# A change to a kernel

A Trainium2 kernel in raw Bass. Each change is traced through the code before it is run; then its result is given, and at the end why.

## The inputs

From the reference program:

~~~python
D_MODEL = 1024
BATCH = 1
SEQ = 1024
DEPTH = 1
DEC_BATCH = 8
DEC_SEQ = 1
PAST_LEN = 8192
PAGE_SIZE = 128
MIX_WIDTH = D_MODEL
SB_WIDTH = MIX_WIDTH // 2
SSM_WIDTH = MIX_WIDTH - SB_WIDTH
SB_HEAD_DIM = 64
SB_HEADS = SB_WIDTH // SB_HEAD_DIM
SB_BIAS_INIT = -8.0
SSM_GROUP = 16
SSM_GROUPS = SSM_WIDTH // SSM_GROUP
SSM_STATE = 64
D_FF = 2816
N_MEM = 256
X_HEADS = 4
X_HEAD_DIM = D_MODEL // X_HEADS
Q_BLOCK = 128
EPS = 1e-6
DT_MIN = 0.001
DT_MAX = 0.1
A_RE_CLIP = -1e-4
kernel_name = 'hymba_stickbreak_s5_macaron_step'
F32 = jnp.float32
~~~

The reference program's inputs, by name, type and shape:

~~~text
x_prompt: float32 [1, 1024, 1024]
x_sample: float32 [8, 1, 1024]
cache_k: float32 [1, 640, 128, 8, 64]
cache_v: float32 [1, 640, 128, 8, 64]
state_ssm_re: float32 [1, 8, 32, 64]
state_ssm_im: float32 [1, 8, 32, 64]
cache_mem_k: float32 [1, 8, 256, 4, 256]
cache_mem_v: float32 [1, 8, 256, 4, 256]
page_table: int32 [8, 64]
mem_prompt: float32 [1, 256, 1024]
g_ffn1: float32 [1, 1024]
w_ffn1_gate: float32 [1, 1024, 2816]
w_ffn1_up: float32 [1, 1024, 2816]
w_ffn1_down: float32 [1, 2816, 1024]
g_mix: float32 [1, 1024]
w_in: float32 [1, 1024, 2048]
sb_bias: float32 [1, 8]
ssm_a_re: float32 [1, 32, 64]
ssm_a_im: float32 [1, 32, 64]
ssm_log_dt: float32 [1, 32]
ssm_b_re: float32 [1, 32, 64, 16]
ssm_b_im: float32 [1, 32, 64, 16]
ssm_c_re: float32 [1, 32, 16, 64]
ssm_c_im: float32 [1, 32, 16, 64]
ssm_d: float32 [1, 512]
w_glu: float32 [1, 512, 512]
b_glu: float32 [1, 512]
g_sb_out: float32 [1, 512]
g_ssm_out: float32 [1, 512]
w_out: float32 [1, 1024, 1024]
g_xattn: float32 [1, 1024]
g_mem: float32 [1, 1024]
w_xq: float32 [1, 1024, 1024]
w_xk: float32 [1, 1024, 1024]
w_xv: float32 [1, 1024, 1024]
w_xo: float32 [1, 1024, 1024]
g_ffn2: float32 [1, 1024]
w_ffn2_gate: float32 [1, 1024, 2816]
w_ffn2_up: float32 [1, 1024, 2816]
w_ffn2_down: float32 [1, 2816, 1024]
g_final: float32 [1024]
~~~

## The kernel

This version passes the check below. Parts that the changes do not touch are left out, as marked.

~~~python
import math
from contextlib import ExitStack
import concourse.bass as bass
from concourse import mybir
from concourse.alu_op_type import AluOpType as ALU
F32 = mybir.dt.float32
F32R = mybir.dt.float32r
I32 = mybir.dt.int32
ACT = mybir.ActivationFunctionType
AX = mybir.AxisListType
ds = bass.ds
P = 128
EPS = 1e-6
KD = 8
NP = 1024
NS = 8
NT = NP + NS
# ... lines 18 to 22 left out
ALL_TILES = [(0, 344), (344, 344), (688, 344)]
# ... lines 24 to 40 left out
    def load(self, eng, n, c, src, shape=None):
# ... lines 42 to 53 left out
    def hi(self, act, n, c, turn, free=None, used=None):
        s = self.slot(n, c)
        act.wait_ge(self.landed[s], 16 * (n // self.ring + 1 if isinstance(n, int) else turn))
        if free is not None:
            act.wait_ge(free, used)
        act.activation(self.k.whi[c % W_RING][:, 0:self.width], self.slots[s][:, 0:self.width], ACT.Copy).then_inc(self.hi_done, 1)
    def lo(self, dve, n, c):
        dve.wait_ge(self.hi_done, n + 1)
        dve.tensor_tensor(self.k.wlo[c % W_RING][:, 0:self.width], self.slots[self.slot(n, c)][:, 0:self.width],
                          self.k.whi[c % W_RING][:, 0:self.width].bitcast(F32), ALU.subtract).then_inc(self.lo_done, 1)
# ... lines 64 to 81 left out
    def __init__(self, k, name, tiles, src, gain, hi, lo, square=None, acc=None, root=None, mean=None, banks=(), blocks=KD,
                 first=1):
# ... lines 84 to 93 left out
    def hi(self, act, m):
        t, k, t0, n = self.at(m)
        act.activation(self.hi_[:, k, t0:t0 + n], self.src(k, t0, n), ACT.Copy, scale=self.gain(k)).then_inc(self.hi_done, 1)
    def lo(self, v, m):
        t, k, t0, n = self.at(m)
        v.wait_ge(self.hi_done, m + 1)
        v.scalar_tensor_tensor(out=self.lo_[:, k, t0:t0 + n], in0=self.src(k, t0, n), scalar=self.gain(k),
                               in1=self.hi_[:, k, t0:t0 + n].bitcast(F32), op0=ALU.mult, op1=ALU.subtract).then_inc(self.lo_done, 1)
# ... lines 102 to 104 left out
        t0, n = self.tiles[t]
# ... lines 106 to 121 left out
    def sums(self, pe, t):
        n = self.tiles[t][1]
        pe.wait_ge(self.added, (t + 1) * (self.blocks - 1))
        if t >= len(self.banks):
            pe.wait_ge(self.averaged, t - len(self.banks) + 1)
        pe.matmul(self.k.ps[self.banks[t % len(self.banks)]][:, 0:n], self.k.ones[:, :], self.acc[:, t, 0:n],
                  start=True, stop=True).then_inc(self.summed, 1)
    def roots(self, act, t):
        t0, n = self.tiles[t]
        act.wait_ge(self.summed, t + 1)
        act.activation(self.mean_[:, t, 0:n], self.k.ps[self.banks[t % len(self.banks)]][:, 0:n], ACT.Copy, scale=1.0 / (self.blocks * P),
                       bias=EPS).then_inc(self.averaged, 1)
        act.wait_ge(self.averaged, t + 1)
        act.activation(self.root[:, t0:t0 + n], self.mean_[:, t, 0:n], ACT.Abs_reciprocal_sqrt).then_inc(self.rooted, 1)
    def invert(self, v, t):
        t0, n = self.tiles[t]
# ... lines 138 to 146 left out
        t0, n = self.tiles[t]
# ... lines 148 to 156 left out
        self.flat = acc[:, :, :].rearrange("p t n -> p (t n)")
        self.scaled = k.place("y_T", [P, KD, NT], 0)
        self.rows = k.place("y_rows", [P, 9, D], 32.25)
        self.mean, self.root, self.step = (k.at(f"y_{n}", [P, 9]) for n in ("mean", "root", "step"))
# ... lines 161 to 167 left out
        t0, n = self.tiles[t]
# ... lines 169 to 174 left out
        t0, n = self.tiles[t]
# ... lines 176 to 186 left out
    def sums(self, pe, g):
        b, m, p = self.GROUPS[g]
        pe.wait_ge(self.added, self.TILES_BEFORE[g] * (KD - 1))
        if 0 < g < 3:
            pe.wait_ge(self.averaged, g)
        for j in range(b, b + m):
            i = pe.matmul(self.k.ps[self.SUM_BANK[g]][0:p, j:j + 1], self.flat[:, j * P:j * P + p], self.k.ones[:, 0:1], start=True, stop=True)
        i.then_inc(self.summed, 1)
    def roots(self, act, g):
        b, m, p = self.GROUPS[g]
        act.wait_ge(self.summed, g + 1)
        act.activation(self.mean[0:p, b:b + m], self.k.ps[self.SUM_BANK[g]][0:p, b:b + m], ACT.Copy, scale=1.0 / D, bias=EPS).then_inc(self.averaged, 1)
        act.wait_ge(self.averaged, g + 1)
        act.activation(self.root[0:p, b:b + m], self.mean[0:p, b:b + m], ACT.Abs_reciprocal_sqrt).then_inc(self.rooted, 1)
# ... lines 201 to 213 left out
        for half in range(2):
# ... lines 215 to 265 left out
    def __init__(self, k, name, count, src, hi, lo, tiles, banks, blocks=KD, late=None, more=(), operand=None):
# ... lines 267 to 272 left out
    def bank(self, c, t):
        return self.banks[(c * len(self.tiles) + t) % len(self.banks)]
# ... lines 275 to 280 left out
    def sp(self, sp):
        self.units(sp, lambda n, c, turn: self.w.load(sp, n, c, self.src(n, c, turn - 1), self.blocks))
# ... lines 283 to 287 left out
        T = len(self.tiles)
        def hi(n, c, turn):
            self.w.hi(act, n, c, turn, self.summed, n * T + T)
# ... lines 291 to 304 left out
        at = (0, 6, 12) if self.late.count() > 15 else (0, 3, 6)
        return at.index(m) if m in at else None
# ... lines 307 to 335 left out
        T = len(self.tiles)
# ... lines 337 to 351 left out
        T = len(self.tiles)
# ... lines 353 to 386 left out
        b, at = divmod(t, self.PERIOD)
# ... lines 388 to 396 left out
        b, at = divmod(t - self.VALUES - (self.PERIOD - 1), self.PERIOD)
# ... lines 398 to 406 left out
class Decode:
# ... lines 408 to 410 left out
    VR = 8
# ... lines 412 to 438 left out
        self.sums = k.sem(f"{name}_sums")
# ... lines 440 to 443 left out
        self.v_used = k.sem(f"{name}_v_used")
# ... lines 445 to 516 left out
        last = 8 * (self.PAGES - 1)
# ... lines 518 to 528 left out
    def own_heads(self, v, b):
        v.wait_ge(self.v_used, (b + 1) * 16)
        v.wait_ge(self.logw, 2 * min(b + 2, Timetable.SCORED_HERE))
        if b == 0:
            v.wait_ge(self.consts, 11)
        v.tensor_tensor(self.own[:, :], self.k.ps[6][:, :], self.mask[:, :], ALU.mult).then_inc(self.own_done, 1)
# ... lines 535 to 555 left out
    def store(self, act, b):
        act.wait_ge(self.columns_done, b + 1)
        act.activation(self.k.osT[:, :, b:b + 1], self.k.ps[6][:, 0:4].rearrange("p (k a) -> p k a", a=1),
                       ACT.Copy).then_inc(self.stored, 1)
# ... lines 560 to 570 left out
        b, quad = divmod(n, 16)
# ... lines 572 to 581 left out
    def columns(self, pe, b):
        pe.wait_ge(self.own_done, b + 1)
        for j in range(4):
            i = pe.matmul(self.k.ps[6][:, j:j + 1], self.own[:, j * P:(j + 1) * P], self.k.ones[:, 0:1],
                          start=True, stop=True)
        i.then_inc(self.columns_done, 1)
# ... lines 588 to 596 left out
        at = lambda name, shape, kb: k.nc.alloc_sbuf_tensor_at(name, shape, F32, offset=k.x_offset + kb * 1024)
# ... lines 598 to 632 left out
class LastWeights:
    PAGES = 64
    BANK = 7
    def __init__(self, k, z):
        at = lambda name, shape, kb: k.nc.alloc_sbuf_tensor_at(name, shape, F32, offset=k.x_offset + int(kb * 1024))
# ... lines 638 to 669 left out
        self.sums, self.later, self.within, self.logw = (self.k.sem(f"lastw_{s}") for s in ("sums", "later", "within", "logw"))
# ... lines 671 to 673 left out
        last = 8 * (self.PAGES - 1)
        bank = self.k.ps[self.BANK]
# ... lines 676 to 690 left out
class Values:
    VR = 16
    FIRST = Timetable.WEIGHED_HERE
    COUNT = NS - FIRST
# ... lines 695 to 698 left out
        self.pages_in, self.weights_in, self.consts, self.v_used, self.own_done, self.columns_done, self.stored, self.exped = (
            k.sem(f"late_v_{s}") for s in ("pages_in", "weights_in", "consts", "used", "own_done", "columns", "stored", "exped"))
# ... lines 701 to 703 left out
    def load_weights(self, sp):
        sp.wait_ge(self.k.weights_kept, 16)
        sp.dma_start(self.w[0][:, :], self.k.ws_dram[0]).then_inc(self.weights_in, 16)
    def last_weights(self, act):
        act.activation(self.w[1][:, :], self.w[1][:, :], ACT.Exp).then_inc(self.exped, 1)
    FIRST_PAGES = range(VR)
    OTHERS = range(VR, COUNT * 64)
# ... lines 711 to 722 left out
    def load(self, eng, parity, pages):
        for n in pages[parity::2]:
            if n >= self.VR:
                eng.wait_ge(self.v_used, n // 4 - self.VR // 4 + 1)
            page = eng.value_load(self.pages[0:1, n:n + 1], min_val=0, max_val=639)
            eng.dma_start(self.vt[:, n % self.VR], self.values[:, ds(page, 1), :]).then_inc(self.v_in[n % self.VR], 16)
    def weigh(self, pe, n):
        b, quad = divmod(n, 16)
# ... lines 731 to 740 left out
    def own_heads(self, v, b):
        v.wait_ge(self.consts, 9)
        v.wait_ge(self.v_used, (b + 1) * 16)
        v.tensor_tensor(self.own[:, b], self.k.ps[self.BANKS[b]], self.mask[:, :], ALU.mult).then_inc(self.own_done, 1)
    def columns(self, pe, b):
        pe.wait_ge(self.own_done, b + 1)
        for j in range(4):
            i = pe.matmul(self.k.ps[self.BANKS[b]][:, j:j + 1], self.own[:, b, j * P:(j + 1) * P], self.k.ones[:, 0:1],
                          start=True, stop=True)
        i.then_inc(self.columns_done, 1)
    def store(self, act, b):
        act.wait_ge(self.columns_done, b + 1)
        act.activation(self.k.osT[:, :, self.FIRST + b:self.FIRST + b + 1],
                       self.k.ps[self.BANKS[b]][:, 0:4].rearrange("p (k a) -> p k a", a=1), ACT.Copy).then_inc(self.stored, 1)
class Kernel:
# ... lines 756 to 760 left out
    def sem(self, name):
        return self.nc.alloc_semaphore(name=name)
    def at(self, name, shape, dt=F32):
# ... lines 764 to 769 left out
    def persistent(self):
# ... lines 771 to 783 left out
        self.psum = self.ctx.enter_context(nc.psum_tensor("banks", [P, 8 * 512], F32))
        self.ps = [self.psum[:, b * 512:(b + 1) * 512] for b in range(8)]
        self.arena = self.cursor
        self.ssm_angle, self.ssm_ck, self.ssm_gt, self.ssm_rot, self.ssm_states = 13, 60, 66, 210, 28
# ... lines 788 to 790 left out
        self.rot_dram = [scratch(f"rot{i}_scratch", [P, 2048]) for i in range(2)]
# ... lines 792 to 802 left out
        columns = lambda name: self.a[name].rearrange("(k p) n -> p k n", p=P)
# ... lines 804 to 815 left out
    def samples_ahead(self):
        nc, a, o, ps, place = self.nc, self.a, self.o, self.ps, self.place
        CH, RING, NFF, FB = 256, 5, FF // 256, FF // P
        T, L, C, G = 16, 8, 16, 32
# ... lines 820 to 824 left out
        scaled = place("a_scaled", [P, 2, 512], 104)
        ac = place("a_ac", [P, 4, 512], 120)
        gT = place("a_gT", [P, FB, 32], 128)
# ... lines 828 to 842 left out
        ck = [place(f"a_ck{i}", [P, T, L + 1, C], 9 * i) for i in range(2)]
# ... lines 844 to 849 left out
        rot = [place(f"a_rot{i}", [P, T, P], 8 * i, ring=True) for i in range(2)]
        half = [place(f"a_half{i}", [P, T * P // 2], 16 + 4 * i, ring=True) for i in range(2)]
# ... lines 852 to 855 left out
        m8 = smalls[:, 288:304]
        s0 = smalls[:, 304:560]
# ... lines 858 to 880 left out
        at = {item: n for n, item in enumerate(order)}
        bank_of = lambda item: ps[5 + at[item] % 2]
        groups_of = lambda i: slice(i // 2 * 8 + i % 2, i // 2 * 8 + 8, 2)
# ... lines 884 to 894 left out
        with nc.Block() as block:
# ... lines 896 to 966 left out
                def take(item, *moves):
                    act.wait_ge(q["turned"], at[item] + 1)
                    for out, in_ in moves:
                        ins = act.activation(out, in_, ACT.Copy)
                    ins.then_inc(q["taken"], 1)
# ... lines 972 to 1023 left out
                def hi(m):
                    t, k = divmod(m, KD)
                    act.wait_ge(q["p_scaled"], m + 1)
                    if m == 0:
                        act.wait_ge(q["stored_ck"], 32)
                        act.wait_ge(q["stored_kernels"], 48)
                    act.activation(self.hhi[:, k, t * 512:(t + 1) * 512], scaled[:, m % 2], ACT.Copy).then_inc(q["p_hi"], 1)
# ... lines 1031 to 1050 left out
            def _(v):
                n_v = [0]
                def step(ins):
                    n_v[0] += 1
                    ins.then_inc(q["v"], 1)
                    v.wait_ge(q["v"], n_v[0])
                def tt(out, x, y, op):
                    step(v.tensor_tensor(out, x, y, op))
# ... lines 1059 to 1121 left out
                def outputs():
                    v.wait_ge(q["taken"], at["c", 1] + 1)
                    cmul(ck[0][:, :, :, :], ck[1][:, :, :, :], by_step(pw[:, 0], L + 1), by_step(pw[:, 1], L + 1),
                         by_state(craw[0], L + 1), by_state(craw[1], L + 1), full(tmp[0], L + 1), full(tmp[1], L + 1), minus_im=True)
                    assert n_v[0] == self.ssm_ck, n_v[0]
# ... lines 1127 to 1240 left out
            def _(pe):
                mm = pe.matmul
# ... lines 1243 to 1247 left out
                def sums(j):
                    pe.wait_ge(q["squared"], j + 1)
                    for k in range(KD):
                        i = mm(SUMS, self.ones[:, :], sq[:, k * NS:(k + 1) * NS], start=k == 0, stop=k == KD - 1)
                    i.then_inc(q["sums"], 1)
# ... lines 1253 to 1282 left out
                for c in range(NFF):
# ... lines 1284 to 1303 left out
                    for i_ in KERNELS(c):
# ... lines 1305 to 1307 left out
                        for m in range(4):
                            t_, e = i_ // 2 * 4 + m, i_ % 2
# ... lines 1310 to 1363 left out
    def ffn1(self):
# ... lines 1365 to 1367 left out
        T, N, GROUPS, DOWNS, DR = 2, NP, FF // 256, 2 * KD, 2
# ... lines 1369 to 1371 left out
        ghi = self.at(f"{name}_ghi", [P, 2, N], F32R)
        glo = self.at(f"{name}_glo", [P, 2, N], F32R)
        sg = self.at(f"{name}_silu", [P, T, 512])
        gt = self.at(f"{name}_g", [P, T, 512])
        GATE, UP = (0, 1), (2, 3)
# ... lines 1377 to 1395 left out
        def weight_unit(n):
            kind, i, f = units[n]
# ... lines 1398 to 1404 left out
        def freed(n):
            kind, i, f = units[n - 3]
# ... lines 1407 to 1410 left out
        with nc.Block() as block:
            @block.sync
            def _(sp):
                def load(n):
                    if n < len(units):
                        src, parts = weight_unit(n)
                        w.load(sp, n, n % 6, src, parts)
# ... lines 1418 to 1441 left out
            def _(act):
# ... lines 1443 to 1445 left out
                def hi(n):
                    w.hi(act, n, n % 6, n // 2 + 1, *(freed(n) if n >= 3 else (None, None)))
# ... lines 1448 to 1547 left out
            def _(pe):
                pe.sem_inc(down_ps, 1)
                def unit_tile(kind, i, f, t):
# ... lines 1551 to 1555 left out
                    bank = (UP if is_up else GATE)[t]
# ... lines 1557 to 1612 left out
    def seven_operands(self, name):
        H, KH = NT // 2, KD // 2
        block = KH * H * 4 / 1024
        where = {"b11": (4, 5), "t2": (6, 7), "t3": (0, 1), "t4": (2, 12), "b21": (3, 8), "t1": (9, 13), "b22": (10, 11)}
        hi = [self.place(f"{name}_{x}_hi", [P, KH, H], block * h, F32R) for x, (h, _) in where.items()]
        lo = [self.place(f"{name}_{x}_lo", [P, KH, H], block * l, F32R) for x, (_, l) in where.items()]
        sums = {x: self.place(f"{name}_{x}", [P, KH, H], block * (16 if x == "t3" else l)) for x, (_, l) in where.items()}
        return hi, lo, [sums[x] for x in where], self.place(f"{name}_acc", [P, 3, 344], 14 * block)
    def seven_ahead(self, proj, gain):
        tiles = ALL_TILES
        H, KH = NT // 2, KD // 2
        B11, T2, T3, T4, _, T1, _ = range(7)
        hi, lo, total, acc = self.seven = self.seven_operands("ffn2")
# ... lines 1626 to 1678 left out
    def ffn_by_seven(self, name, gate, up, down, gain):
        a, ps = self.a, self.ps
        tiles = ALL_TILES
        T, N = len(tiles), NT
        GROUPS = FF // 256
        TILES_DOWN = KD * T
        H, S, KH = NT // 2, NT // 4, KD // 2
# ... lines 1686 to 1690 left out
        ghi = self.at(f"{name}_ghi", [P, 2, N], F32R)
        glo = self.at(f"{name}_glo", [P, 2, N], F32R)
# ... lines 1693 to 1703 left out
        final = Final(self, tiles, y_acc, y_square)
# ... lines 1705 to 1710 left out
        X, Y, Z = (self.psum[:, b * 512:(b + 2) * 512].rearrange("p (a n) -> p a n", a=2)[:, :, 0:S] for b in (0, 2, 4))
        SLOT = [[X, Y, Z, Y, X, Z, Y], [X, Z, Y, Z, X, Y, Z]]
        cols = lambda x, half: x[:, half * H:(half + 1) * H].rearrange("p (a n) -> p a n", a=2)
# ... lines 1714 to 1734 left out
        with self.nc.Block() as block:
# ... lines 1736 to 1749 left out
            def _(act):
                def split(i, ph, o):
# ... lines 1752 to 1847 left out
            def _(v):
                def low(i, ph, o):
                    n = 7 * ph + o
                    v.wait_ge(w_hi, i * LOS + (n + 1))
                    ins = v.tensor_tensor(half_slot(self.wlo, n), SOURCE[o], half_slot(self.whi, n).bitcast(F32), ALU.subtract)
# ... lines 1853 to 2083 left out
        self.last = last = LastKeys(self, self.place("last_q", [P, 512], 132), self.place("last_pages", [1, 64], 134, I32))
# ... lines 2085 to 2120 left out
    def attention(self):
# ... lines 2122 to 2140 left out
        S = {n: self.sem(f"at_{n}") for n in names}
        stores = [self.sem(f"at_stores{r}") for r in range(2)]
        last = self.last_weights
        last.begin_sums()
        self.X = nc.alloc_sbuf_tensor_at("s_X", [P, 32, P + 40], F32, offset=self.x_offset)
# ... lines 2146 to 2162 left out
        with nc.Block() as block:
            @block.sync
            def _(sp):
                sp.dma_start(bias[:, :], a["sb_bias"].rearrange("(a n) -> a n", a=1).to_broadcast([P, 8])).then_inc(S["bias_in"], 16)
# ... lines 2167 to 2179 left out
                for j in range(PAIRS):
                    for name, rows, done in (("k_prompt", ktm, "k_rows"), ("v_prompt", vtm, "v_rows")):
                        sp.wait_ge(S[done], j * 2 + 2)
# ... lines 2183 to 2186 left out
            def _(pool):
# ... lines 2188 to 2192 left out
                pool.memset(self.X[:, :, P:], 0.0).then_inc(self.x_cleared, 1)
            @block.scalar
            def _(act):
# ... lines 2196 to 2216 left out
                def take(item):
# ... lines 2218 to 2229 left out
                    else:
# ... lines 2231 to 2234 left out
                        act.activation(wT[:, s % 2, h, n0:n1], ps[4 + n % 2][:, 0:n1 - n0], ACT.Copy).then_inc(S["taken"], 1)
# ... lines 2236 to 2270 left out
            def _(pe):
# ... lines 2272 to 2287 left out
                def turn(item):
                    n = number[item]
                    if n >= 2:
# ... lines 2291 to 2293 left out
                        else:
                            pe.wait_ge(S["taken"], sum(x[0] == "turn" for x in items[:n - 1]))
# ... lines 2296 to 2308 left out
                def values(s):
# ... lines 2310 to 2316 left out
                    pe.wait_ge(S["taken"], sum(x[0] == "turn" for x in items[:number[of_step(s)[-1]] + 1]))
# ... lines 2318 to 2326 left out
                for i in range(STEPS + 3):
# ... lines 2328 to 2332 left out
                    for c in range(2):
                        if 2 <= i < STEPS + 2 and c < len(chunks(i - 2)):
                            for item in of_chunk(i - 2, c):
                                turn(item)
# ... lines 2337 to 2339 left out
                        values(i - 3)
    def ssm(self):
        nc, a, o, ps = self.nc, self.a, self.o, self.ps
        T, L, C, G = 16, 8, 16, 32
        XW, SW = P + 40, P + 1
        place = self.place
        rot = [place(f"s_rot{i}", [P, T, P], 8 * i) for i in range(2)]
        ck = [place(f"s_ck{i}", [P, T, L + 1, C], 81 + 9 * i) for i in range(2)]
        gm = self.gm
        toep = place("s_toep", [P, G, P], 115)
        smalls = place("s_smalls", [P, 560], 131)
# ... lines 2351 to 2376 stand in the diff
        names = ("rot_in", "ck_in", "smalls_in", "toep_in", "cleared", "quad", "taken", "v", "ystores", "split_hi",
# ... lines 2378 to 2397 stand in the diff
                taps = self.kg_dram.rearrange("c (g n) -> c g n", g=G)
                others = late_v.OTHERS
                for l in range(L):
                    sp.dma_start(toep[l * C:(l + 1) * C, :, l * C:P], taps[:, :, 0:(L - l) * C]).then_inc(q["toep_in"], 16)
                    late_v.load(sp, 1, others[4 * l:4 * l + 4])
                late_v.load(sp, 1, others[4 * L:])
                sp.wait_ge(q["taken"], kinds["final"] + 1)
                for j, dst in enumerate(("ssm_re_prompt", "ssm_im_prompt")):
                    sp.dma_start(o[dst].rearrange("g p -> (g p)").rearrange("(r x) -> r x", x=P), srows[0:T, j]).then_inc(q["ystores"], 16)
# ... lines 2407 to 2414 stand in the diff
                glu.w.next_stage(sp, 4, "m")
                sp.wait_ge(q["ystores"], 64)
            @block.gpsimd
            def _(pool):
                pool.memset(toep[:, :, :], 0.0).then_inc(q["cleared"], 1)
                late_v.prepare(pool)
                late_v.load(pool, 0, late_v.OTHERS)
            @block.scalar
            def _(act):
                glu.credits_drain(act)
                def take(kind, i, out, in_, func=ACT.Copy, last=True, **kw):
                    act.wait_ge(q["quad"], kinds[kind] + i + 1)
                    ins = act.activation(out, in_, func, **kw)
                    if last:
                        ins.then_inc(q["taken"], 1)
                def bank(kind, i):
                    return ps[(kinds[kind] + i) % 4]
                late_v.last_weights(act)
                for i in range(16):
                    b = bank("gsum", i)[:, 0:2 * XW].rearrange("p (i n) -> p i n", i=2)
# ... lines 2435 to 2469 stand in the diff
                        act.wait_ge(q["gated"], m - 1)
                    act.activation(sig[:, m % 2, 0:size], ps[bank_][:, 0:size], ACT.Sigmoid,
                                   bias=self.b_glu[:, n:n + 1]).then_inc(glu.drained, 1)
                glu.act(act, gate, ahead=False)
            @block.vector
            def _(v):
                glu.credits_dve(v)
                n_v = [0]
                def step(ins):
                    n_v[0] += 1
                    ins.then_inc(q["v"], 1)
                    v.wait_ge(q["v"], n_v[0])
                def tt(out, x, y, op):
                    step(v.tensor_tensor(out, x, y, op))
                def cmul(re, im, ar, ai, br, bi, t0, t1, minus_im=False):
                    tt(t0, ar, br, ALU.mult)
                    tt(t1, ai, bi, ALU.mult)
                    tt(re, t0, t1, ALU.subtract)
                    tt(t0, ar, bi, ALU.mult)
                    tt(t1, ai, br, ALU.mult)
                    if minus_im:
# ... lines 2491 to 2545 stand in the diff
                    v.tensor_tensor(self.ossm[:, n, t0:t0 + size], sig[:, m % 2, 0:size], gT[:, n, t0:t0 + size],
                                    ALU.mult).then_inc(q["gated"], 1)
                glu.dve(v, gated, ahead=False)
            @block.tensor
            def _(pe):
                def quad(kind, i):
                    n = kinds[kind] + i
                    if n >= 4:
                        pe.wait_ge(q["taken"], n - 3)
                    return ps[n % 4]
                def done(ins):
                    ins.then_inc(q["quad"], 1)
                mm, turn = pe.matmul, pe.transpose
                pe.wait_ge(self.x_built, 16 * 80)
                pe.wait_ge(self.gm_in, 32)
                for t_ in range(T):
                    b = quad("gsum", t_)
                    for j in range(2):
                        for e in range(2):
                            ins = mm(b[e * 64:e * 64 + 64, j * XW:(j + 1) * XW], gm[j][:, t_, e * 64:e * 64 + 64], X[:, 2 * t_ + e], start=True, stop=True)
                    done(ins)
                quads_of_values = iter(range(Values.COUNT * 16))
                def weigh(count):
                    for _ in range(count):
# ... lines 2570 to 2620 stand in the diff
        off = (self.ring_start if ring else self.arena) + int(kb * 1024) // 32 * 32
        size = 4
        for n in shape[1:]:
            size *= n
        assert off + size <= (self.ring_end if ring else self.nc.sbuf_usable_end), name
        return self.nc.alloc_sbuf_tensor_at(name, shape, dt, offset=off)
    def memory(self):
        nc, a, o, ps = self.nc, self.a, self.o, self.ps
        NM = 256
        place = self.place
        rows = self.m_rows
        mT = place("m_T", [P, KD, NM], 8)
# ... lines 2633 to 2642 left out
        halves = [Late(self, "mns", [(NP, NS)], lambda k, t0, n: self.oT[:, k, t0:t0 + n], None, None, None,
# ... lines 2644 to 2654 left out
        with nc.Block() as block:
# ... lines 2656 to 2685 left out
            def _(v):
# ... lines 2687 to 2689 left out
                def drain(n, c, t, t0, size, bank):
                    dst = (self.mkT, mvT)[n % 2]
                    v.tensor_tensor(dst[:, n // 2, :], ps[bank][:, 0:size], late.inverse_rms(0), ALU.mult).then_inc(proj.drained, 1)
# ... lines 2693 to 2706 left out
            def _(pe):
# ... lines 2708 to 2720 left out
                pe.wait_ge(halves[1].averaged, 3)
# ... lines 2722 to 2729 left out
    def add_product(self, name, weight, hi, lo, next_stage, late=None, after=None, ahead=None):
# ... lines 2731 to 2734 left out
        with nc.Block() as block:
# ... lines 2736 to 2745 left out
            def _(v):
                proj.credits_dve(v)
                proj.credits_drain(v)
                def add(n, c, t, t0, size, bank):
                    x = self.xT[:, ds(n, 1), t0:t0 + size]
                    v.tensor_tensor(x, x, self.ps[bank][:, 0:size].rearrange("p (a n) -> p a n", a=1), ALU.add).then_inc(proj.drained, 1)
# ... lines 2752 to 2755 left out
    def mix(self):
        place = self.place
        hi = place("mix_hi", [P, KD, NT], 0, F32R)
        lo = place("mix_lo", [P, KD, NT], 81, F32R)
        late = Late(self, "mix_n", ALL_TILES, lambda k, t0, n: (self.oT, self.ossm)[k // 4][:, k % 4, t0:t0 + n],
                    lambda k: self.gains[:, 6, k:k + 1], hi, lo)
        self.add_product("mix", "w_out", hi, lo, "xq", late, lambda sp: sp.wait_ge(self.memory_stored, 32))
    def cross_queries(self):
        nc, a, place = self.nc, self.a, self.place
# ... lines 2765 to 2775 left out
        with nc.Block() as block:
# ... lines 2777 to 2783 left out
            def _(v):
                proj.credits_dve(v)
                proj.credits_drain(v)
                def drain(n, c, t, t0, size, bank):
# ... lines 2788 to 2793 left out
    def cross(self):
        nc, a, ps, place = self.nc, self.a, self.ps, self.place
# ... lines 2796 to 2801 left out
        sums = place("c_sums", [P, 2, 4], 44.8)
# ... lines 2803 to 2821 left out
        with nc.Block() as block:
            @block.sync
            def _(sp):
                def load(n):
                    if n >= 4:
                        sp.wait_ge(q["reduced"], n - 3)
                    sp.dma_start(cache[:, n % 4], a["cache_mem_k"][n].rearrange("(b p) n -> p b n", p=P)).then_inc(cache_in[n % 4], 16)
                def load_v(b):
                    sp.dma_start(values[b], a["cache_mem_v"][b].rearrange("(b p) n -> p b n", p=P)).then_inc(v_in[b], 16)
                def query(n):
                    if n >= 2:
                        sp.wait_ge(q["product"], n - 1)
                    sp.dma_start(qb[:, n % 2], self.xq_dram[n:n + 1, :].to_broadcast([P, D])).then_inc(qb_in[n % 2], 16)
# ... lines 2835 to 3059 left out
~~~

## The check

Each version is built for the chip and then run in the instruction-level simulator with its race detector on. The run must end, and the outputs must be finite and agree with the reference within bounds. A version can fail by a data race, a semaphore race, a deadlock, NaN or inf, wrong values, a read of memory that it has not written, or a refusal by the build. The simulator fills memory that was never written with NaN and refuses most reads of bytes that still belong to an earlier tile.

## Change 1, to the kernel above

~~~diff
--- before.py
+++ after.py
@@ -2351,26 +2351,28 @@
         gsm = place("s_gsm", [P, 2, T, NS], 133.5)
         sn = place("s_sn", [P, 4, NS, T], 134.5)
         srows = place("s_srows", [P, 4, P], 136.5)
-        ys = place("s_ys", [NS, 512], 138.5)
+        ys = place("s_ys", [NS, 512], 43.25)
         pw = smalls[:, 0:288].rearrange("p (i k t) -> p i k t", i=2, k=L + 1)
         m8 = smalls[:, 288:304]
         s0 = smalls[:, 304:560].rearrange("p (i b t) -> p i b t", i=2, b=NS)
         X = self.X
-        t = [place(f"s_t{i}", [P, T * P], at) for i, at in enumerate((16, 24, 99, 107))]
+        t = [place(f"s_t{i}", [P, T * P], at) for i, at in enumerate((16, 24))]
+        t += [place(f"s_t{2 + i}", [P, T // 2 * P], 99 + 4 * i) for i in range(2)]
+        decay = place("s_decay", [P, T, P], 107)
         S = [place("s_S0", [P, T, SW], 33), nc.alloc_sbuf_tensor_at("s_S1", [P, T, SW], F32, offset=self.x_offset + 22 * 1024)]
-        yg = place("s_yg", [P, L, 512], 0)
+        yg = place("s_yg", [P, L, 512], 48)
         gT = place("s_gT", [P, 4, NT], 16)
         ghi = place("s_ghi", [P, 4, NT], 33, F32R)
         glo = place("s_glo", [P, 4, NT], 81, F32R)
         self.ossm = place("ossm", [P, 4, NT], 125.5)
-        sig = place("s_sig", [P, 2, 344], 50)
+        sig = place("s_sig", [P, 2, 344], 52)
         self.first_half = Late(self, "mn0", [(0, 344), (344, 344), (688, 336)], lambda k, t0, n: self.oT[:, k, t0:t0 + n], None, None,
-                               None, place("s_nsquare", [P, 6, 344], 48), place("s_nacc", [P, 3, 344], 56.09375),
+                               None, place("s_nsquare", [P, 6, 344], 0), place("s_nacc", [P, 3, 344], 8.09375),
                                place("s_nroot", [P, NT], 103), place("s_nmean", [P, 3, 344], 107.25), [4, 5], blocks=4)
         self.m_rows = place("m_rows", [P, 2, D], 0)
         vw = place("s_vw", [P, 512], 41.25)
         late_v = Values(self, place("s_vt", [P, Values.VR, 512], 0, ring=True), vw, self.last_weights,
-                        place("s_vown", [P, Values.COUNT, 512], 99), place("s_vmask", [P, 512], 45.5),
+                        place("s_vown", [P, Values.COUNT, 512], 111.5), place("s_vmask", [P, 512], 138.5),
                         place("s_vpages", [1, Values.COUNT * 64], 80.125, I32))
         glu = Project(self, "glu", 4, lambda n, c, half: a["w_glu"].rearrange("(k p) n -> p k n", p=P)[:, :, n * P:(n + 1) * P],
                       ghi, glo, ALL_TILES, [0, 1, 2, 3, 4, 5], blocks=4, operand=lambda pe, t: pe.wait_ge(q["split_lo"], t + 1))
@@ -2378,20 +2380,25 @@
                  "split_lo", "gated", "scaled")
         q = {n: self.sem(f"s_{n}") for n in names}
         groups_of = lambda i: slice(i // 2 * 8 + i % 2, i // 2 * 8 + 8, 2)
+        halves = (slice(0, T // 2), slice(T // 2, T))
+        READY, PER_HALF, FINAL = 10, 14, 4
         quads, kinds = 0, {}
-        for kind, n in (("gsum", 16), ("final", 1), ("y", 8), ("ysample", 8), ("turn", 9)):
+        for kind, n in (("gsum", 16), ("ysample", 8), ("y", 8), ("final", 1), ("turn", 9)):
             kinds[kind] = quads
             quads += n
         with nc.Block() as block:
             @block.sync
             def _(sp):
                 late_v.load_pages(sp)
-                late_v.load_weights(sp)
-                for i in range(2):
-                    sp.dma_start(rot[i][:, :, :].rearrange("p t n -> p (t n)"), self.rot_dram[i]).then_inc(q["rot_in"], 16)
                 sp.dma_start(smalls[:, :], self.smalls_dram).then_inc(q["smalls_in"], 16)
-                sp.wait_ge(late_v.pages_in, 16)
-                late_v.load(sp, 1, late_v.FIRST_PAGES)
+                for h, half in enumerate(halves):
+                    for i in range(2):
+                        sp.dma_start(rot[i][:, half].rearrange("p t n -> p (t n)"),
+                                     self.rot_dram[i][:, h * T // 2 * P:(h + 1) * T // 2 * P]).then_inc(q["rot_in"], 16)
+                    if h == 0:
+                        late_v.load_weights(sp)
+                        sp.wait_ge(late_v.pages_in, 16)
+                        late_v.load(sp, 1, late_v.FIRST_PAGES)
                 for i in range(2):
                     sp.dma_start(ck[i][:, :, :, :].rearrange("p t k c -> p (t k c)"), self.ck_dram[i]).then_inc(q["ck_in"], 16)
                 sp.wait_ge(q["cleared"], 1)
@@ -2407,8 +2414,9 @@
                 for j, dst in enumerate(("ssm_re_sample", "ssm_im_sample")):
                     sp.dma_start(o[dst].rearrange("b (t x) -> (b t) x", x=P), srows[:, 2 + j]).then_inc(q["ystores"], 16)
                 sp.wait_ge(q["taken"], kinds["turn"])
+                sp.wait_ge(late_v.v_used, 16 * Values.COUNT - 3)
+                glu.sp(sp)
                 sp.wait_ge(late_v.v_used, 16 * Values.COUNT)
-                glu.sp(sp)
                 sp.dma_start(self.xT[:, :, :].rearrange("p k n -> p (k n)"), self.x_dram).then_inc(self.x_back, 16)
                 sp.wait_ge(q["taken"], kinds["turn"] + 9)
                 sp.dma_start(self.m_rows[:, :, :], a["mem_prompt"].rearrange("(b p) n -> p b n", p=P)).then_inc(self.rows_ahead, 16)
@@ -2435,35 +2443,34 @@
                     for j in range(2):
                         take("gsum", i, S[j][:, i, 1:SW], b[:, j, 0:P], last=False)
                     take("gsum", i, gsm[:, :, i], b[:, :, XW - NS:XW])
-                for t_ in range(2):
-                    self.first_half.squares(act, t_)
-                take("final", 0, srows[0:T, 0:2].rearrange("p i x -> p (i x)"), bank("final", 0)[0:T, 0:2 * P], last=False)
-                take("final", 0, srows[:, 2:4].rearrange("p i x -> p (i x)"), bank("final", 0)[:, 2 * P:4 * P])
-                self.first_half.squares(act, 2)
-                for i in range(8):
-                    if i == 2:
-                        for t_ in range(3):
-                            self.first_half.roots(act, t_)
-                    take("y", i, yg[:, :, :].rearrange("p l (g c) -> p g l c", c=C)[:, groups_of(i)],
-                         bank("y", i).rearrange("p (g l c) -> p g l c", g=4, l=L), ACT.Gelu_apprx_tanh)
                 for i in range(8):
                     take("ysample", i, ys[:, :].rearrange("p (g c) -> p g c", c=C)[:, groups_of(i)],
                          bank("ysample", i)[0:NS].rearrange("p (g n) -> p g n", g=4)[:, :, 0:C], ACT.Gelu_apprx_tanh)
                 for i in range(8):
-                    if i == 6:
-                        for n in range(2):
-                            glu.w.hi(act, n, n, 1)
+                    take("y", i, yg[:, :, :].rearrange("p l (g c) -> p g l c", c=C)[:, groups_of(i)],
+                         bank("y", i).rearrange("p (g l c) -> p g l c", g=4, l=L), ACT.Gelu_apprx_tanh)
+                    if i >= 4 and i < 7:
+                        act.wait_ge(q["v"], READY + 2 * PER_HALF)
+                        self.first_half.squares(act, i - 4)
+                take("final", 0, srows[0:T, 0:2].rearrange("p i x -> p (i x)"), bank("final", 0)[0:T, 0:2 * P], last=False)
+                take("final", 0, srows[:, 2:4].rearrange("p i x -> p (i x)"), bank("final", 0)[:, 2 * P:4 * P])
+                for i in range(8):
                     take("turn", i, gT[:, :, i:NP:L], bank("turn", i).rearrange("p (k n) -> p k n", k=4))
                 take("turn", 8, gT[:, :, NP:NT], bank("turn", 8)[:, 0:4 * NS].rearrange("p (k n) -> p k n", k=4))
-                for b in range(Values.COUNT):
-                    late_v.store(act, b)
-                act.wait_ge(q["scaled"], 12)
+                for t_ in range(3):
+                    self.first_half.roots(act, t_)
+                late_v.store(act, 0)
                 act.wait_ge(q["taken"], kinds["turn"] + 9)
-                act.wait_ge(q["ystores"], 64)
                 for t_, (t0, n) in enumerate(ALL_TILES):
                     act.activation(ghi[:, :, t0:t0 + n], gT[:, :, t0:t0 + n], ACT.Copy).then_inc(q["split_hi"], 1)
                     if t_ == 0:
-                        glu.w.hi(act, 2, 2, 2)
+                        act.wait_ge(late_v.v_used, 16 * Values.COUNT)
+                        for n_ in range(2):
+                            glu.w.hi(act, n_, n_, 1)
+                glu.w.hi(act, 2, 2, 2)
+                late_v.store(act, 1)
+                act.wait_ge(q["scaled"], 12)
+                act.wait_ge(q["ystores"], 64)
                 def gate(n, c, tt, t0, size, bank_):
                     m = n * 3 + tt
                     if m >= 2:
@@ -2491,55 +2498,65 @@
                         step(v.scalar_tensor_tensor(out=im, in0=t0, scalar=-1.0, in1=t1, op0=ALU.mult, op1=ALU.subtract))
                     else:
                         tt(im, t0, t1, ALU.add)
-                v3 = lambda x: x[:, :].rearrange("p (t j) -> p t j", t=T)
-                R0, R1 = rot[0][:, :, :], rot[1][:, :, :]
-                g0, g1 = S[0][:, :, 1:SW], S[1][:, :, 1:SW]
-                v.wait_ge(q["rot_in"], 32)
-                v.wait_ge(q["smalls_in"], 16)
-                v.wait_ge(q["taken"], kinds["gsum"] + 16)
-                tt(v3(t[2]), R0, g0, ALU.mult)
-                tt(v3(t[3]), R1, g1, ALU.mult)
-                tt(v3(t[0]), v3(t[2]), v3(t[3]), ALU.add)
-                tt(v3(t[2]), R0, g1, ALU.mult)
-                tt(v3(t[3]), R1, g0, ALU.mult)
-                tt(v3(t[1]), v3(t[2]), v3(t[3]), ALU.subtract)
-                step(v.tensor_copy(v3(t[2]), m8.rearrange("p (t a) -> p t a", a=1).to_broadcast([P, T, P])))
-                step(v.memset(v3(t[2])[:, :, 0:1], 0.0))
-                for i in range(2):
-                    step(v.tensor_tensor_scan(t[i][:, :], t[2][:, :], t[i][:, :], 0.0, ALU.mult, ALU.add))
-                tt(v3(t[2]), R0, v3(t[0]), ALU.mult)
-                tt(v3(t[3]), R1, v3(t[1]), ALU.mult)
-                tt(g0, v3(t[2]), v3(t[3]), ALU.subtract)
-                tt(v3(t[2]), R0, v3(t[1]), ALU.mult)
-                tt(v3(t[3]), R1, v3(t[0]), ALU.mult)
-                tt(g1, v3(t[2]), v3(t[3]), ALU.add)
+                def states(h, half):
+                    flat = slice(h * T // 2 * P, (h + 1) * T // 2 * P)
+                    v3 = lambda x: x.rearrange("p (t j) -> p t j", j=P)
+                    R0, R1 = rot[0][:, half], rot[1][:, half]
+                    g0, g1 = S[0][:, half, 1:SW], S[1][:, half, 1:SW]
+                    t0, t1, t2, t3 = t[0][:, flat], t[1][:, flat], t[2][:, :], t[3][:, :]
+                    tt(v3(t2), R0, g0, ALU.mult)
+                    tt(v3(t3), R1, g1, ALU.mult)
+                    tt(t0, t2, t3, ALU.add)
+                    tt(v3(t2), R0, g1, ALU.mult)
+                    tt(v3(t3), R1, g0, ALU.mult)
+                    tt(t1, t2, t3, ALU.subtract)
+                    for x in (t0, t1):
+                        step(v.tensor_tensor_scan(x, decay[:, half].rearrange("p t j -> p (t j)"), x, 0.0, ALU.mult, ALU.add))
+                    tt(v3(t2), R0, v3(t0), ALU.mult)
+                    tt(v3(t3), R1, v3(t1), ALU.mult)
+                    tt(g0, v3(t2), v3(t3), ALU.subtract)
+                    tt(v3(t2), R0, v3(t1), ALU.mult)
+                    tt(v3(t3), R1, v3(t0), ALU.mult)
+                    tt(g1, v3(t2), v3(t3), ALU.add)
                 for i in range(2):
                     step(v.memset(S[i][:, :, 0:1], 0.0))
+                v.wait_ge(q["smalls_in"], 16)
+                step(v.tensor_copy(decay[:, :, :], m8.rearrange("p (t a) -> p t a", a=1).to_broadcast([P, T, P])))
+                step(v.memset(decay[:, :, 0:1], 0.0))
                 ar, ai = (pw[:, i, 1:2].to_broadcast([P, NS, T]) for i in range(2))
                 cmul(sn[:, 0], sn[:, 1], ar, ai, s0[:, 0], s0[:, 1], sn[:, 2], sn[:, 3])
+                assert n_v[0] == READY, n_v[0]
+                for h, half in enumerate(halves):
+                    v.wait_ge(q["rot_in"], 32 * (h + 1))
+                    v.wait_ge(q["taken"], kinds["gsum"] + half.stop)
+                    states(h, half)
+                    assert n_v[0] == READY + (h + 1) * PER_HALF, n_v[0]
                 for i in range(2):
                     tt(sn[:, i], sn[:, i], gsm[:, i].rearrange("p t b -> p b t"), ALU.add)
                 for i in range(2):
                     step(v.tensor_copy(sn[:, 2 + i, 0], S[i][:, :, P:P + 1].rearrange("p t a -> p (t a)")))
-                assert n_v[0] == self.ssm_states, n_v[0]
+                assert n_v[0] == READY + 2 * PER_HALF + FINAL, n_v[0]
                 for t_ in range(3):
                     self.first_half.adds(v, t_)
+                late_v.own_heads(v, 0)
+                def split(t_):
+                    t0, n = ALL_TILES[t_]
+                    v.wait_ge(q["split_hi"], t_ + 1)
+                    v.tensor_tensor(glo[:, :, t0:t0 + n], gT[:, :, t0:t0 + n], ghi[:, :, t0:t0 + n].bitcast(F32),
+                                    ALU.subtract).then_inc(q["split_lo"], 1)
+                split(0)
+                for n in range(2):
+                    glu.w.lo(v, n, n)
+                split(1)
+                split(2)
+                glu.w.lo(v, 2, 2)
+                late_v.own_heads(v, 1)
                 for t_ in range(3):
                     self.first_half.invert(v, t_)
                     t0, n = self.first_half.tiles[t_]
                     for k in range(4):
                         x = self.oT[:, k, t0:t0 + n]
                         v.tensor_tensor(x, x, self.first_half.inverse_rms(t_), ALU.mult).then_inc(q["scaled"], 1)
-                for b in range(Values.COUNT):
-                    late_v.own_heads(v, b)
-                for n in range(2):
-                    glu.w.lo(v, n, n)
-                for t_, (t0, n) in enumerate(ALL_TILES):
-                    v.wait_ge(q["split_hi"], t_ + 1)
-                    v.tensor_tensor(glo[:, :, t0:t0 + n], gT[:, :, t0:t0 + n], ghi[:, :, t0:t0 + n].bitcast(F32),
-                                    ALU.subtract).then_inc(q["split_lo"], 1)
-                    if t_ == 0:
-                        glu.w.lo(v, 2, 2)
                 def gated(n, c, tt_, t0, size, bank_):
                     m = n * 3 + tt_
                     v.wait_ge(glu.drained, 6 + m + 1)
@@ -2570,51 +2587,58 @@
                         n = next(quads_of_values, None)
                         if n is not None:
                             late_v.weigh(pe, n)
-                weigh(13)
-                pe.wait_ge(q["v"], self.ssm_states)
+                def outputs(kind, i):
+                    b = quad(kind, i)
+                    for m in range(4):
+                        t_, e = i // 2 * 4 + m, i % 2
+                        g = 2 * t_ + e
+                        r = slice(e * 64, e * 64 + 64)
+                        cols = slice(m * P, (m + 1) * P)
+                        if kind == "y":
+                            out, x, states = b[:, cols], X[:, g, 0:P], [S[j][r, t_, 0:P] for j in range(2)]
+                        else:
+                            cols = slice(m * P, m * P + C)
+                            out, x, states = b[0:NS, cols], X[:, g, P:P + NS], [s0[r, j, :, t_] for j in range(2)]
+                        steps = L if kind == "y" else 1
+                        mm(out, x, toep[:, g, 0:steps * C], start=True, stop=False)
+                        for j in range(2):
+                            ins = mm(out, states[j], ck[j][r, t_, 1:steps + 1].rearrange("p k c -> p (k c)"), start=False, stop=j == 1)
+                    done(ins)
+                weigh(4)
+                pe.wait_ge(q["toep_in"], 16 * L)
+                pe.wait_ge(q["ck_in"], 32)
+                pe.wait_ge(q["smalls_in"], 16)
+                for i in range(8):
+                    outputs("ysample", i)
+                    weigh(i % 2)
+                for i in range(8):
+                    if i % 4 == 0:
+                        pe.wait_ge(q["v"], READY + (i // 4 + 1) * PER_HALF)
+                    outputs("y", i)
+                    weigh(2)
+                pe.wait_ge(q["v"], READY + 2 * PER_HALF + FINAL)
                 b = quad("final", 0)
                 for i in range(2):
                     turn(b[0:T, i * P:(i + 1) * P], sn[:, 2 + i, 0], self.ident[:, :])
                 for i in range(2):
                     ins = turn(b[:, (2 + i) * P:(3 + i) * P], sn[:, i].rearrange("p b t -> p (b t)"), self.ident[:, :])
                 done(ins)
-                pe.wait_ge(q["toep_in"], 16 * L)
-                pe.wait_ge(q["ck_in"], 32)
-                for kind in ("y", "ysample"):
-                    for i in range(8):
-                        b = quad(kind, i)
-                        for m in range(4):
-                            t_, e = i // 2 * 4 + m, i % 2
-                            g = 2 * t_ + e
-                            r = slice(e * 64, e * 64 + 64)
-                            cols = slice(m * P, (m + 1) * P)
-                            if kind == "y":
-                                out, x, s = b[:, cols], X[:, g, 0:P], [S[j][r, t_, 0:P] for j in range(2)]
-                            else:
-                                cols = slice(m * P, m * P + C)
-                                out, x, s = b[0:NS, cols], X[:, g, P:P + NS], [s0[r, j, :, t_] for j in range(2)]
-                            steps = L if kind == "y" else 1
-                            mm(out, x, toep[:, g, 0:steps * C], start=True, stop=False)
-                            for j in range(2):
-                                ins = mm(out, s[j], ck[j][r, t_, 1:steps + 1].rearrange("p k c -> p (k c)"), start=False, stop=j == 1)
-                        done(ins)
-                        if kind == "y" and i == 1:
-                            for t_ in range(3):
-                                self.first_half.sums(pe, t_)
-                        weigh(1)
-                pe.wait_ge(q["taken"], kinds["turn"])
+                pe.wait_ge(q["taken"], kinds["y"] + 8)
                 for l in range(8):
-                    weigh(1)
                     b = quad("turn", l)
                     for m in range(4):
                         ins = turn(b[:, m * P:(m + 1) * P], yg[:, l, m * P:(m + 1) * P], self.ident[:, :])
                     done(ins)
+                    weigh(1)
                 b = quad("turn", 8)
                 for m in range(4):
                     ins = turn(b[:, m * NS:(m + 1) * NS], ys[:, m * P:(m + 1) * P], self.ident[0:NS, 0:NS])
                 done(ins)
-                for b in range(Values.COUNT):
-                    late_v.columns(pe, b)
+                for t_ in range(3):
+                    self.first_half.sums(pe, t_)
+                weigh(32)
+                late_v.columns(pe, 0)
+                late_v.columns(pe, 1)
                 pe.wait_ge(q["taken"], kinds["turn"] + 9)
                 glu.pe(pe)
     def place(self, name, shape, kb, dt=F32, ring=False):
~~~

### Trace

**Step 1. The hunks in order.**
- Placement: `ys` to 43.25, `yg` to 48, `sig` to 52, square/acc to 0 and 8.09375. `s_t2` and `s_t3` are halved at 99 and 103, `decay` is new at 107, `vown` goes to 111.5 and `vmask` to 138.5.
- Kinds: the order becomes gsum, ysample, y, final, turn. Constants READY 10, PER_HALF 14, FINAL 4.
- sync head: `smalls` first, `rot` in halves, and weights and first pages between the halves.
- sync tail: `glu.sp` now starts after `v_used >= 16*COUNT-3`.
- scalar: ysample before y, squares inside y, roots after turns, `store` split, `w.hi` moved.
- vector: states by halves, decay prepared first, splits and `own_heads` interleaved.
- tensor: `weigh(13)` becomes `weigh(4)`, ysample then y, final late, sums after turns, `weigh(32)`, two `columns`.

**Step 2. Kinds and quads.** gsum 0, ysample 16, y 24, final 32, turn 33. PE issues in that order and scalar takes in that order. Bank n%4 with `taken >= n-3` is kept. The turns wait for `kinds["y"]+8` = 32, which covers all `yg` and `ys` takes. This is consistent.

**Step 3. Step counts, which are build asserts.** Before the first assert: two memsets, copy, memset, then `cmul` with six steps, so 10. Per half: six `tt`, two scans, six `tt`, so 14. After: two adds and two copies, so 4. All asserts hold. Shapes: a half of `rot` is [P,8,128], and `t2` is 1024 wide, matching `flat`. The scan resets at column 0 of each t because `decay[:, :, 0:1]` is zero.

**Step 4. Bytes in the arena.** `rot` 0-16, `t0`/`t1` 16-32, `S0` 33-41.06, `vw` 41.25-43.25, `ys` 43.25-45.25, `yg` 48-64, `ck` 81-99, `t2`/`t3` 99-107, `decay` 107-115, `toep` 115-131. `ys` does not meet `vmask` (138.5-140.5), and `srows` ends at 138.5. Does `yg` meet `gm`? The placement of `gm` is left out, so this is not decided here.

`nsquare` 0-8.06 covers `rot`. Squares wait for `q["v"] >= 38`, after the last `rot` read. `ghi` 33-49.125 covers `vw`, `ys` and the start of `yg`. Scalar passes `store(act, 0)`, which needs `columns_done` 1, `own_done` 1 and `v_used` 16, so `vw` has been read. It also passes `taken >= turn+9`, so both others have been read.

**Step 5. `vown`.** Two rows at 111.5-115.5 if COUNT is 2, as the `16 * Values.COUNT` waits and the calls for 0 and 1 suggest. Row 1 enters `toep` by half a KiB. `own_heads(v, 1)` waits for `v_used` 32, which comes from PE matmuls issued after every `toep` read. The TensorE page says matmuls complete in program order, so that order holds.

**Step 6. `m_rows` at 0-8 against `nsquare`.** Its DMA waits for `taken`, which does not itself cover the vector adds. `glu.sp` in front may wait on `lo_done`, which follows the adds, but the load lines are left out. This stays open as a lesser question.

**Step 7. `weigh(13)` became `weigh(4)`: do other queues depend on that count?** The sync queue still runs the unchanged loop:
`for l in range(L):` / `sp.dma_start(toep[...]).then_inc(q["toep_in"], 16)` / `late_v.load(sp, 1, others[4 * l:4 * l + 4])`.
`load` says `if n >= self.VR: eng.wait_ge(self.v_used, n // 4 - self.VR // 4 + 1)`, with VR 16 and `others` starting at 16.

By hand, sync takes the odd positions:
- l=0: `toep_in` to 16, pages 17 and 19, quad 4, needs `v_used >= 1`.
- l=1: `toep_in` to 32, pages 21 and 23, needs 2.
- l=2: to 48, needs 3.
- l=3: to 64, pages 29 and 31, needs 7-4+1 = 4.
- l=4: to 80, pages 33 and 35, needs 8-4+1 = 5.
- l=6: pages 41 and 43, needs 7, and only then is the l=7 `toep` DMA issued.

So the eighth `toep` DMA needs `v_used >= 7`.

**Step 8. What raises `v_used` by then?** PE in the new version: the gsum loop has no weigh in it, then `weigh(4)`, then
`pe.wait_ge(q["toep_in"], 16 * L)`, which is 128.
The weigh calls inside the ysample, y and turn loops come after this wait on the same queue. `own_heads` waits `(b + 1) * 16` for 16 quads, and `load` counts one per four pages, so one quad adds 1. The increment itself is in the left-out body of `weigh`, but both waits fix its rate. Four quads give `v_used` = 4.

Sync passes l=3 on 4, issues `toep` for l=4, and stops at page 33 waiting for 5. `toep_in` can reach only 5*16 = 80. PE waits for 128 and never issues quad 4 (the fifth), so `v_used` stays 4. Neither can move.

**Step 9. Could another queue break the ring?** The `toep` DMAs are printed only on sync. The pool queue loads parity 0 with the same `v_used` limits, so it also stops at page 32. Scalar waits for the ysample quads, vector finishes its states and then waits for squares. None of them raises `v_used` or `toep_in`. In the old code `weigh(13)` gave up to 13, well above the 7 needed, and the `toep_in` wait came after it; that slack is what the change removes.

**Step 10. Remaining places.** `glu.sp` at 29 frees only the first four page slots of the ring. Whether the weight slots fit there is in left-out lines. Sums on banks 4 and 5 come after the turns, and roots follow on scalar after turn 8, so no second cycle appears. The mask at 138.5 lies in `ossm`, but `gated` needs `glu.drained`, which follows `columns(pe, 1)` and so `own_done` 2.

**Step 11. Weighing.** The cycle between sync (`v_used >= 5` at page 33) and tensor (`toep_in >= 128`) is certain on every schedule and lies before any y output. The open placement questions of steps 4, 6 and 10 are only possible, and they lie behind the stop. The forecast is that the run never ends: a deadlock in the `ssm` block.

Verdict before the run: it deadlocks (chance of passing: 3 in 100).

### Result

The version failed with a semaphore race.

~~~text
SemaphoreRace: SP (I-25740) increments semaphore 160:s_rot_in from 32 to 48 and is not ordered after DVE (I-27853)'s wait for it >= 32, which can be met by SP (I-25623) (incremented it to 16), SP (I-25624) (incremented it to 32) and also by SP (I-25624) (incremented it to 32) and this update: on hardware the wait may pass after either.
~~~

## Trying a fix

The message concerns `s_rot_in`: DVE waits for at least 32, SP's first two DMAs raise it to 16 and 32, and SP's third raises it to 48. The change splits the two `rot` loads into four of 16 each, and DVE's first `v.wait_ge(q["rot_in"], 32 * (h + 1))` counts only the first pair. SP's waits on weights and pages before the second pair say nothing about `rot_in`, so the third increment follows neither that wait nor the two increments. SP must see 32 before issuing it; that needs no new semaphore and leaves the halves. The other multi-load waits printed in the `ssm` body count full totals. Steps 7 to 9's cycle remains: four quads give `v_used` 4, page 33 needs 5, PE needs `toep_in` 128. Issuing all eight `toep` loads before the paced pages removes it and keeps `weigh(4)`.

~~~diff
--- before.py
+++ after.py
@@ -2400,4 +2400,5 @@
                         sp.wait_ge(late_v.pages_in, 16)
                         late_v.load(sp, 1, late_v.FIRST_PAGES)
+                        sp.wait_ge(q["rot_in"], 32)
                 for i in range(2):
                     sp.dma_start(ck[i][:, :, :, :].rearrange("p t k c -> p (t k c)"), self.ck_dram[i]).then_inc(q["ck_in"], 16)
@@ -2407,6 +2408,5 @@
                 for l in range(L):
                     sp.dma_start(toep[l * C:(l + 1) * C, :, l * C:P], taps[:, :, 0:(L - l) * C]).then_inc(q["toep_in"], 16)
-                    late_v.load(sp, 1, others[4 * l:4 * l + 4])
-                late_v.load(sp, 1, others[4 * L:])
+                late_v.load(sp, 1, others)
                 sp.wait_ge(q["taken"], kinds["final"] + 1)
                 for j, dst in enumerate(("ssm_re_prompt", "ssm_im_prompt")):
~~~

The third and fourth `rot` increments now follow the two that DVE's wait for 32 counts. The `toep` loads no longer depend on `v_used`, so PE passes 128 after four quads, and its 28 later quads release the remaining pages; the same odd pages load in the same order. The remaining risk lies in what the stop hid: `glu.sp` starting at 29, where two weight slots likely fill exactly four page slots, and `yg` beside `gm`. Chance of passing: 73 in 100.

The patched version passed the check.

The run confirms the two edits together, on the simulator only, since the patched version was not run on a chip; neither was tested alone. The wait on `rot_in` cures the race by supplying missing order and keeps the halves. It gives up overlap: the second pair, and all that sync issues behind it, waits for the first to land. The second edit gives up the interleaving of `toep` and page loads.

## Why change 1 failed

An increment that a wait for at least a count did not count is safe if it is ordered after the wait or after the increments that the wait counted. Before the change there were two `rot` DMAs and one wait for their full total, so no other increment could stand in.

The Trainium skill's DMA page gives the reason: a DMA raises its semaphore by up to 16 separate engine completions, so with a shared semaphore a later DMA's early completions can fill an earlier one's count. A chip could therefore be harmed: `tt(v3(t2), R0, g0, ALU.mult)` may read bytes of `rot` that have not landed.

The trace in hindsight. No step visited `v.wait_ge(q["rot_in"], 32 * (h + 1))`. Step 1 noted "`rot` in halves" and step 3 checked only shapes, step counts and the scan's reset. Asking which increments can make up the first 32 would have shown the race. Step 11 then ranked the cycle first, although this wait guards the first vector half.

The cycle of steps 7 to 9 recounts correctly. It is likely a second real fault, but its count rests on the left-out body of `weigh`, and no run showed it: the race was reported instead of the deadlock that step 11 forecast, and the patched version removed both at once. That the patched version passed also means that the open questions of steps 4, 6 and 10 brought no failure in the check.

To carry over. When several DMAs share a semaphore and a consumer waits for only some of them, as when one load is split so that work can start on the first part, check for each partial wait whether every later increment is ordered after that wait or after the increments that the wait counts. Either order is enough. Without either, a cumulative threshold does not tell which DMA landed.
